# Attention key split and score matmuls, and the forget-gate bias operands, moved to full 128-row contractions

A Trainium2 kernel in Tile, reviewed for correctness before it was run.

## The reference

~~~python
import math
import jax, jax.numpy as jnp
from jax import lax
import numpy as np
D_MODEL = 1024
BATCH = 1
SEQ = 512
DEPTH = 2
HEAD_DIM = 64
BLOCK = 128
LRU_WIDTH = D_MODEL // 2
LRU_BLOCKS = 8
LRU_BLOCK = LRU_WIDTH // LRU_BLOCKS
CONV_WIDTH = 4
LRU_C = 8.0
FOX_HEADS = (D_MODEL // 2) // HEAD_DIM
DIL_HEADS = (D_MODEL // 2) // HEAD_DIM
DIL_PATTERN = ((128, 1), (512, 4), (2048, 16))
SWA_Q_HEADS = (D_MODEL // 2) // HEAD_DIM
SWA_KV_HEADS = 2
SWA_WINDOW = 128
MEM_LEN = 256
XA_HEADS = 4
XA_HEAD_DIM = D_MODEL // XA_HEADS
D_FF = 4 * D_MODEL
ROPE_THETA = 10000.0
EPS = 1e-6
N_EVEN = (DEPTH + 1) // 2
N_ODD = DEPTH // 2
FOX_W = FOX_HEADS * HEAD_DIM
DIL_W = DIL_HEADS * HEAD_DIM
SWA_QW = SWA_Q_HEADS * HEAD_DIM
SWA_KW = SWA_KV_HEADS * HEAD_DIM
AB_IN = 2 * LRU_WIDTH + 3 * FOX_W + FOX_HEADS
AB_MIX = LRU_WIDTH + FOX_W
CD_IN = 3 * DIL_W + SWA_QW + 2 * SWA_KW
CD_MIX = DIL_W + SWA_QW
kernel_name = "hybrid_rglru_fox_dilated_swa_trunk"
def rmsnorm(x, g):
    xf = x.astype(jnp.float32)
    y = xf * lax.rsqrt(jnp.mean(xf * xf, axis=-1, keepdims=True) + EPS)
    return (y * g.astype(jnp.float32)).astype(x.dtype)
def rope(x, pos):
    half = x.shape[-1] // 2
    inv = ROPE_THETA ** (-jnp.arange(half, dtype=jnp.float32) / half)
    ang = pos.astype(jnp.float32)[:, None] * inv[None, :]
    cos = jnp.cos(ang)[None, :, None, :]
    sin = jnp.sin(ang)[None, :, None, :]
    xf = x.astype(jnp.float32)
    x1, x2 = xf[..., :half], xf[..., half:]
    return jnp.concatenate([x1 * cos - x2 * sin, x2 * cos + x1 * sin], axis=-1).astype(x.dtype)
def causal_depthwise_conv(u, w, b):
    out = lax.conv_general_dilated(
        u, w[:, None, :].astype(u.dtype), window_strides=(1,),
        padding=[(CONV_WIDTH - 1, 0)], dimension_numbers=("NWC", "WIO", "NWC"),
        feature_group_count=u.shape[-1])
    return out + b.astype(u.dtype)
def _linear_recurrence_combine(e1, e2):
    a1, b1 = e1
    a2, b2 = e2
    return a1 * a2, a2 * b1 + b2
def rg_lru(u, w_a, b_a, w_i, b_i, lam):
    bsz, s, c = u.shape
    uf = u.astype(jnp.float32)
    ub = uf.reshape(bsz, s, LRU_BLOCKS, LRU_BLOCK)
    r = jax.nn.sigmoid(jnp.einsum("bsgc,gcd->bsgd", ub, w_a.astype(jnp.float32)).reshape(bsz, s, c) + b_a.astype(jnp.float32))
    i = jax.nn.sigmoid(jnp.einsum("bsgc,gcd->bsgd", ub, w_i.astype(jnp.float32)).reshape(bsz, s, c) + b_i.astype(jnp.float32))
    log_a = -LRU_C * r * jax.nn.softplus(-lam.astype(jnp.float32))
    a = jnp.exp(log_a)
    x_in = jnp.sqrt(-jnp.expm1(2.0 * log_a)) * (i * uf)
    _, h = lax.associative_scan(_linear_recurrence_combine, (a, x_in), axis=1)
    return h.astype(u.dtype)
def forgetting_attention(q, k, v, log_f):
    s_len = q.shape[1]
    scale = q.shape[-1] ** -0.5
    c = jnp.cumsum(log_f, axis=1).transpose(0, 2, 1)
    outs = []
    for blk in range(s_len // BLOCK):
        q0, q1 = blk * BLOCK, (blk + 1) * BLOCK
        sc = jnp.einsum("bqhd,bkhd->bhqk", q[:, q0:q1], k[:, :q1]).astype(jnp.float32) * scale
        bias = c[:, :, q0:q1, None] - c[:, :, None, :q1]
        mask = jnp.arange(q0, q1)[:, None] >= jnp.arange(q1)[None, :]
        p = jax.nn.softmax(jnp.where(mask, sc + bias, -jnp.inf), axis=-1)
        outs.append(jnp.einsum("bhqk,bkhd->bqhd", p, v[:, :q1].astype(jnp.float32)))
    return jnp.concatenate(outs, axis=1).astype(q.dtype)
def banded_partial(q, k, v, max_dist):
    n, l, hk, g, dh = q.shape
    nb = -(-l // BLOCK)
    lp = nb * BLOCK
    pad = lp - l
    qb = jnp.pad(q, ((0, 0), (0, pad), (0, 0), (0, 0), (0, 0))).reshape(n, nb, BLOCK, hk, g, dh)
    kp = jnp.pad(k, ((0, 0), (BLOCK, pad), (0, 0), (0, 0))).reshape(n, nb + 1, BLOCK, hk, dh)
    vp = jnp.pad(v, ((0, 0), (BLOCK, pad), (0, 0), (0, 0))).reshape(n, nb + 1, BLOCK, hk, dh)
    kb = jnp.concatenate([kp[:, :-1], kp[:, 1:]], axis=2)
    vb = jnp.concatenate([vp[:, :-1], vp[:, 1:]], axis=2)
    sc = jnp.einsum("nbqhgd,nbkhd->nbhgqk", qb, kb).astype(jnp.float32) * dh ** -0.5
    qpos = jnp.arange(BLOCK)[:, None] + BLOCK
    kpos = jnp.arange(2 * BLOCK)[None, :]
    dist = qpos - kpos
    blk = jnp.arange(nb)[:, None, None]
    valid = (dist >= 0) & (dist <= max_dist) & (blk * BLOCK - BLOCK + kpos >= 0)
    sc = jnp.where(valid[None, :, None, None], sc, -jnp.inf)
    m = jnp.max(sc, axis=-1)
    p = jnp.exp(sc - m[..., None])
    den = jnp.sum(p, axis=-1)
    num = jnp.einsum("nbhgqk,nbkhd->nbqhgd", p, vb.astype(jnp.float32)).reshape(n, lp, hk, g, dh)[:, :l]
    m = m.transpose(0, 1, 4, 2, 3).reshape(n, lp, hk, g)[:, :l]
    den = den.transpose(0, 1, 4, 2, 3).reshape(n, lp, hk, g)[:, :l]
    return num, m, den
def dilated_attention(q, k, v):
    bsz, s, h, dh = q.shape
    nums, ms, dens = [], [], []
    for window, dil in DIL_PATTERN:
        l = s // dil
        def to_classes(t):
            return t.reshape(bsz, l, dil, h, dh).transpose(0, 2, 1, 3, 4).reshape(bsz * dil, l, h, dh)
        num, m, den = banded_partial(to_classes(q)[:, :, :, None, :], to_classes(k), to_classes(v), window // dil)
        nums.append(num[:, :, :, 0].reshape(bsz, dil, l, h, dh).transpose(0, 2, 1, 3, 4).reshape(bsz, s, h, dh))
        ms.append(m[..., 0].reshape(bsz, dil, l, h).transpose(0, 2, 1, 3).reshape(bsz, s, h))
        dens.append(den[..., 0].reshape(bsz, dil, l, h).transpose(0, 2, 1, 3).reshape(bsz, s, h))
    m_tot = ms[0]
    for m in ms[1:]:
        m_tot = jnp.maximum(m_tot, m)
    num_tot = sum(nm * jnp.exp(m - m_tot)[..., None] for nm, m in zip(nums, ms))
    den_tot = sum(dn * jnp.exp(m - m_tot) for dn, m in zip(dens, ms))
    return (num_tot / den_tot[..., None]).astype(q.dtype)
def sliding_window_sink_attention(q, k, v, sink):
    bsz, s, hq, dh = q.shape
    hk = k.shape[2]
    g = hq // hk
    num, m, den = banded_partial(q.reshape(bsz, s, hk, g, dh), k, v, SWA_WINDOW - 1)
    sink_g = sink.astype(jnp.float32).reshape(hk, g)
    m2 = jnp.maximum(m, sink_g)
    w = jnp.exp(m - m2)
    out = num * w[..., None] / (den * w + jnp.exp(sink_g - m2))[..., None]
    return out.reshape(bsz, s, hq, dh).astype(q.dtype)
def mixer_rglru_fox(h, w_in, conv_w, conv_b, w_a, b_a, w_i, b_i, lam, b_f, w_out):
    bsz, s, _ = h.shape
    z = h @ w_in
    u, gate, q, k, v, f_logit = jnp.split(
        z, [LRU_WIDTH, 2 * LRU_WIDTH, 2 * LRU_WIDTH + FOX_W, 2 * LRU_WIDTH + 2 * FOX_W, 2 * LRU_WIDTH + 3 * FOX_W], axis=-1)
    y_a = rg_lru(causal_depthwise_conv(u, conv_w, conv_b), w_a, b_a, w_i, b_i, lam) * jax.nn.gelu(gate)
    log_f = jax.nn.log_sigmoid(f_logit.astype(jnp.float32) + b_f.astype(jnp.float32))
    shp = (bsz, s, FOX_HEADS, HEAD_DIM)
    y_b = forgetting_attention(q.reshape(shp), k.reshape(shp), v.reshape(shp), log_f).reshape(bsz, s, FOX_W)
    return jnp.concatenate([y_a, y_b], axis=-1) @ w_out
def mixer_dilated_swa(h, w_in, sink, w_out):
    bsz, s, _ = h.shape
    pos = jnp.arange(s)
    z = h @ w_in
    qc, kc, vc, qd, kd, vd = jnp.split(
        z, [DIL_W, 2 * DIL_W, 3 * DIL_W, 3 * DIL_W + SWA_QW, 3 * DIL_W + SWA_QW + SWA_KW], axis=-1)
    dshp = (bsz, s, DIL_HEADS, HEAD_DIM)
    y_c = dilated_attention(rope(qc.reshape(dshp), pos), rope(kc.reshape(dshp), pos), vc.reshape(dshp))
    kshp = (bsz, s, SWA_KV_HEADS, HEAD_DIM)
    y_d = sliding_window_sink_attention(rope(qd.reshape(bsz, s, SWA_Q_HEADS, HEAD_DIM), pos),
                                        rope(kd.reshape(kshp), pos), vd.reshape(kshp), sink)
    return jnp.concatenate([y_c.reshape(bsz, s, DIL_W), y_d.reshape(bsz, s, SWA_QW)], axis=-1) @ w_out
def memory_cross_attention(h, mem, g_mem, w_q, w_kv, w_o):
    bsz, s, _ = h.shape
    mem_n = rmsnorm(mem, g_mem)
    q = (h @ w_q).reshape(bsz, s, XA_HEADS, XA_HEAD_DIM)
    k, v = jnp.split(mem_n @ w_kv, 2, axis=-1)
    k = k.reshape(bsz, -1, XA_HEADS, XA_HEAD_DIM)
    v = v.reshape(bsz, -1, XA_HEADS, XA_HEAD_DIM)
    sc = jnp.einsum("bqhd,bkhd->bhqk", q, k).astype(jnp.float32) * XA_HEAD_DIM ** -0.5
    p = jax.nn.softmax(sc, axis=-1)
    o = jnp.einsum("bhqk,bkhd->bqhd", p, v.astype(jnp.float32)).astype(h.dtype)
    return o.reshape(bsz, s, D_MODEL) @ w_o
def squared_relu_mlp(h, w_up, w_down):
    return jnp.square(jax.nn.relu(h @ w_up)) @ w_down
def setup_inputs(seed: int = 0) -> dict:
    key = jax.random.key(seed)
    ks = iter(jax.random.split(key, 40))
    f32 = jnp.float32
    def nrm(shape, scale):
        return scale * jax.random.normal(next(ks), shape, f32)
    def gain(shape):
        return 1.0 + 0.05 * jax.random.normal(next(ks), shape, f32)
    a8 = jax.random.uniform(next(ks), (N_EVEN, LRU_WIDTH), f32, 0.9, 0.999)
    a0 = a8 ** (1.0 / LRU_C)
    lru_lambda = jnp.log(a0) - jnp.log1p(-a0)
    return {
        "x": nrm((BATCH, SEQ, D_MODEL), 1.0),
        "mem": nrm((BATCH, MEM_LEN, D_MODEL), 1.0),
        "ab_norm": gain((N_EVEN, D_MODEL)),
        "ab_w_in": nrm((N_EVEN, D_MODEL, AB_IN), D_MODEL ** -0.5),
        "ab_conv_w": nrm((N_EVEN, CONV_WIDTH, LRU_WIDTH), CONV_WIDTH ** -0.5),
        "ab_conv_b": nrm((N_EVEN, LRU_WIDTH), 0.05),
        "lru_w_a": nrm((N_EVEN, LRU_BLOCKS, LRU_BLOCK, LRU_BLOCK), LRU_BLOCK ** -0.5),
        "lru_b_a": nrm((N_EVEN, LRU_WIDTH), 0.05),
        "lru_w_i": nrm((N_EVEN, LRU_BLOCKS, LRU_BLOCK, LRU_BLOCK), LRU_BLOCK ** -0.5),
        "lru_b_i": nrm((N_EVEN, LRU_WIDTH), 0.05),
        "lru_lambda": lru_lambda,
        "fox_b_f": jax.random.uniform(next(ks), (N_EVEN, FOX_HEADS), f32, 1.0, 4.0),
        "ab_w_out": nrm((N_EVEN, AB_MIX, D_MODEL), AB_MIX ** -0.5),
        "cd_norm": gain((N_ODD, D_MODEL)),
        "cd_w_in": nrm((N_ODD, D_MODEL, CD_IN), D_MODEL ** -0.5),
        "cd_sink": nrm((N_ODD, SWA_Q_HEADS), 0.5),
        "cd_w_out": nrm((N_ODD, CD_MIX, D_MODEL), CD_MIX ** -0.5),
        "xa_norm": gain((DEPTH, D_MODEL)),
        "xa_mem_norm": gain((DEPTH, D_MODEL)),
        "xa_w_q": nrm((DEPTH, D_MODEL, D_MODEL), D_MODEL ** -0.5),
        "xa_w_kv": nrm((DEPTH, D_MODEL, 2 * D_MODEL), D_MODEL ** -0.5),
        "xa_w_o": nrm((DEPTH, D_MODEL, D_MODEL), D_MODEL ** -0.5),
        "mlp_norm": gain((DEPTH, D_MODEL)),
        "mlp_w_up": nrm((DEPTH, D_MODEL, D_FF), D_MODEL ** -0.5),
        "mlp_w_down": nrm((DEPTH, D_FF, D_MODEL), D_FF ** -0.5),
        "final_norm": gain((D_MODEL,)),
    }
def reference(x, mem, ab_norm, ab_w_in, ab_conv_w, ab_conv_b, lru_w_a, lru_b_a, lru_w_i, lru_b_i,
              lru_lambda, fox_b_f, ab_w_out, cd_norm, cd_w_in, cd_sink, cd_w_out,
              xa_norm, xa_mem_norm, xa_w_q, xa_w_kv, xa_w_o, mlp_norm, mlp_w_up, mlp_w_down, final_norm):
    h = x
    for layer in range(DEPTH):
        j = layer // 2
        if layer % 2 == 0:
            h = h + mixer_rglru_fox(rmsnorm(h, ab_norm[j]), ab_w_in[j], ab_conv_w[j], ab_conv_b[j],
                                    lru_w_a[j], lru_b_a[j], lru_w_i[j], lru_b_i[j], lru_lambda[j],
                                    fox_b_f[j], ab_w_out[j])
        else:
            h = h + mixer_dilated_swa(rmsnorm(h, cd_norm[j]), cd_w_in[j], cd_sink[j], cd_w_out[j])
        h = h + memory_cross_attention(rmsnorm(h, xa_norm[layer]), mem, xa_mem_norm[layer],
                                       xa_w_q[layer], xa_w_kv[layer], xa_w_o[layer])
        h = h + squared_relu_mlp(rmsnorm(h, mlp_norm[layer]), mlp_w_up[layer], mlp_w_down[layer])
    return rmsnorm(h, final_norm)
_drawn_inputs = setup_inputs
def setup_inputs(seed=0):
    import zlib
    import numpy as np
    out = dict(_drawn_inputs(seed))
    spreads = {}
    factors = {'lru_b_a': 8.0,
     'lru_b_i': 8.0,
     'cd_norm': 4.137,
     'cd_sink': 37.099,
     'xa_norm': 8.0,
     'xa_mem_norm': 5.948}
    for name, (base, spread) in spreads.items():
        noise = np.random.default_rng([zlib.crc32(name.encode()), seed]).standard_normal(out[name].shape)
        drawn = base * np.exp(spread * noise) if base else spread * noise
        out[name] = __import__('jax').numpy.asarray(drawn.astype(out[name].dtype))
    for name, factor in factors.items():
        out[name] = (out[name] * factor).astype(out[name].dtype)
    return out
~~~

## The kernel before

This version passed the check below.

Parts that the change does not touch are left out, as marked.

~~~python
import math
from contextlib import ExitStack
import numpy as np
import concourse.bass as bass
import concourse.tile as tile
from concourse import mybir
F32 = mybir.dt.float32
F32R = mybir.dt.float32r
BF16 = mybir.dt.bfloat16
AF = mybir.ActivationFunctionType
ALU = mybir.AluOpType
AX = mybir.AxisListType
PSUM = bass.MemoryType.PSUM
S = 512
D = 1024
MEM = 256
EPS = 1e-6
NEG = -1e30
_COLS = {}
_N = 0
for _name, _w in [
    ("ab_norm", 8), ("cd_norm", 8), ("xa_norm", 16), ("xa_mem_norm", 16), ("mlp_norm", 16),
# ... lines 23 to 27 left out
NPAR = _N
def build(ctx, tc, a):
    nc = tc.nc
    V, A, G, T, SY = nc.vector, nc.scalar, nc.gpsimd, nc.tensor, nc.sync
    cst = ctx.enter_context(tc.tile_pool(name="cst", bufs=1))
    big = ctx.enter_context(tc.tile_pool(name="big", bufs=1))
    wp = ctx.enter_context(tc.tile_pool(name="wp", bufs=3))
    wk = ctx.enter_context(tc.tile_pool(name="wk", bufs=1))
    sm = ctx.enter_context(tc.tile_pool(name="sm", bufs=4))
    psm = ctx.enter_context(tc.tile_pool(name="psm", bufs=4, space=PSUM))
    pss = ctx.enter_context(tc.tile_pool(name="pss", bufs=2, space=PSUM))
    pst = ctx.enter_context(tc.tile_pool(name="pst", bufs=1, space=PSUM))
    BUFS = {"hgh": 8, "hgl": 8, "acth": 8, "actl": 8, "qkh": 4, "qkl": 4, "v": 4,
            "kv": 8, "pth": 4, "ptl": 4}
    cnt = [0]
    def t2k(tag, dt=F32, shape=None):
        cnt[0] += 1
        return wk.tile(shape or [128, 512], dt, tag=tag, name=f"{tag}_{cnt[0]}", bufs=BUFS[tag])
# ... lines 46 to 48 left out
    def pmm():
        cnt[0] += 1
        return psm.tile([128, 512], F32, tag="mm", name=f"mm_{cnt[0]}", bufs=3)
    def psc():
        cnt[0] += 1
        return pss.tile([128, 512], F32, tag="s", name=f"s_{cnt[0]}", bufs=2)
    def ptr():
        cnt[0] += 1
        return pst.tile([128, 512], F32, tag="t", name=f"t_{cnt[0]}", bufs=2)
    def ppv():
        cnt[0] += 1
        return pst.tile([128, 512], F32, tag="pv", name=f"pv_{cnt[0]}", bufs=1)
    def small(w, tag="sm", bufs=6, dt=F32):
        cnt[0] += 1
        return sm.tile([128, w], dt, tag=f"{tag}{w}", name=f"{tag}_{cnt[0]}", bufs=bufs)
    par = cst.tile([128, NPAR], F32, name="par")
# ... lines 65 to 68 left out
    hT = big.tile([128, 8, S], F32, name="hT")
    started = []
    fraw = cst.tile([128, 8, 8], F32, name="fraw")
    first = wp.tile([128, 1024], F32, tag="wr", name="wr_first", bufs=2)
    for e in range(8):
# ... lines 74 to 76 left out
        if e in (0, 2):
            c = slice(e * 256, e * 256 + 512)
            SY.dma_start(out=first[:, c], in_=a["ab_w_in"][0][:, c])
    ident = cst.tile([128, 128], F32, name="ident")
    SY.dma_start(out=ident, in_=a["ident"])
    ones = cst.tile([128, 2], F32R, name="ones")
# ... lines 83 to 98 left out
    def merge(*lists):
        tot = [max(sum(s[0] for s in x), 1e-9) for x in lists]
        at = [0] * len(lists)
        done = [0.0] * len(lists)
        while True:
            left = [i for i in range(len(lists)) if at[i] < len(lists[i])]
            if not left:
# ... lines 106 to 117 left out
    def hi_lo(hi, lo, src, scale=None):
        if scale is None:
            A.activation(out=hi, in_=src, func=AF.Copy)
            V.tensor_tensor(out=lo, in0=src, in1=hi.bitcast(F32), op=ALU.subtract)
        else:
            A.activation(out=hi, in_=src, func=AF.Copy, scale=scale)
            V.scalar_tensor_tensor(out=lo, in0=src, scalar=scale, in1=hi.bitcast(F32),
                                   op0=ALU.mult, op1=ALU.subtract)
    def chunk(src):
        cnt[0] += 1
        i = cnt[0]
        started.append(i)
        with tc.high_priority(100 if len(started) > 4 else 0):
            raw = wp.tile([128, 1024], F32, tag="wr", name=f"wr_{i}", bufs=2)
            h = wp.tile([128, 1024], F32R, tag="wh", name=f"wh_{i}", bufs=3)
            lo = wp.tile([128, 1024], F32R, tag="wl", name=f"wl_{i}", bufs=3)
# ... lines 134 to 136 left out
    def mm3(ps, wh, wl, xh, xl, start, stop):
        T.matmul(ps, lhsT=wh, rhs=xh, start=start, stop=False)
        T.matmul(ps, lhsT=wh, rhs=xl, start=False, stop=False)
        T.matmul(ps, lhsT=wl, rhs=xh, start=False, stop=stop)
    def proj(src, xs, after, n=S, ks=range(8), need=(), give=(), bank=None):
        st = {}
        def f(k):
            def g():
                if not st:
                    st["ps"] = (bank or pmm)()[:, :n]
                    st["w"] = [c.rearrange("p (k m) -> p k m", k=8) for c in (src if type(src) is tuple else chunk(src))]
                h, lo = st["w"]
                mm3(st["ps"], h[:, k, :], lo[:, k, :], xs[k][0], xs[k][1], k == ks[0], k == ks[-1])
                if k == ks[-1]:
                    after(st["ps"])
            return g
        return [step(0.65 * n / S, f(k), need[k] if len(need) == 8 else need if k == ks[0] else (), give if k == ks[-1] else ()) for k in ks]
    def proj2(src, xs, k0, afters, need=(), banks=None):
        st = {}
# ... lines 156 to 168 left out
    def proj_v(srcs, xs, out, nb, store, give=()):
        st = {}
        def f(kk, k2):
            def g():
# ... lines 173 to 178 left out
                for b in range(nb):
                    c = slice(b * 128, (b + 1) * 128)
                    xh, xl = xs[k][0][:, c], xs[k][1][:, c]
                    T.matmul(st["ps"][b], lhsT=xh, rhs=h[:, k2, :], start=k == 0, stop=False)
                    T.matmul(st["ps"][b], lhsT=xh, rhs=lo[:, k2, :], start=False, stop=False)
                    T.matmul(st["ps"][b], lhsT=xl, rhs=h[:, k2, :], start=False, stop=k == 7)
                if k == 7:
                    for b in range(nb):
# ... lines 187 to 193 left out
    class Stats:
        def __init__(self, nb=4, late=False):
            cnt[0] += 1
            self.late = late
            self.nb, self.n, self.i = nb, nb * 128, cnt[0]
        def square(self, out, src, eng):
            if eng is A:
                A.activation(out=out, in_=src, func=AF.Square)
            else:
                eng.tensor_tensor(out=out, in0=src, in1=src, op=ALU.mult)
        def add(self, e, src, sq=A, eng=G):
            n = self.n
            if e == 0:
                self.ssq = wk.tile([128, S], F32, tag="ssq", name=f"ssq_{self.i}", bufs=1)[:, :n]
                self.square(self.ssq, src, sq)
            else:
                q = wk.tile([128, S], F32, tag="sq", name=f"sq_{self.i}_{e}", bufs=2)[:, :n]
# ... lines 211 to 215 left out
        def last(self, src, c):
# ... lines 217 to 219 left out
            q = wk.tile([128, S], F32, tag="sq", name=f"sq_{self.i}_{c}", bufs=2)[:, :n]
            V.tensor_tensor(out=q, in0=src, in1=src, op=ALU.mult)
            V.tensor_tensor(out=x[1], in0=q, in1=x[0].bitcast(F32), op=ALU.subtract)
            return x
        def rstd(self, b0=0, nb=None, more=()):
# ... lines 225 to 237 left out
    half_neg = cst.tile([128, 4], F32, name="half_neg")
    G.memset(half_neg, -0.5)
    def spread(r, nb=4):
        ps = ptr()
        for b in range(nb):
            T.matmul(ps[:, b * 128:(b + 1) * 128], lhsT=r[:, b:b + 1].to_broadcast([128, 128]),
                     rhs=ident, start=True, stop=True)
        return ps
    Rt = cst.tile([128, S], F32, name="Rt")
    def log1p_of(out, e, w, tag):
        d = small(w, tag=tag)
        V.tensor_scalar(out=d, in0=e, scalar1=2.0, scalar2=None, op0=ALU.add)
        V.reciprocal(out=d, in_=d)
        V.tensor_tensor(out=d, in0=d, in1=e, op=ALU.mult)
        d2 = small(w, tag=tag)
        V.tensor_tensor(out=d2, in0=d, in1=d, op=ALU.mult)
        acc = small(w, tag=tag)
        V.tensor_scalar(out=acc, in0=d2, scalar1=1.0 / 17, scalar2=1.0 / 15, op0=ALU.mult, op1=ALU.add)
        for n in (13, 11, 9, 7, 5, 3, 1):
            V.tensor_tensor(out=acc, in0=acc, in1=d2, op=ALU.mult)
            V.tensor_scalar(out=acc, in0=acc, scalar1=1.0 / n, scalar2=None, op0=ALU.add)
        V.tensor_tensor(out=acc, in0=acc, in1=d, op=ALU.mult)
        V.tensor_scalar(out=out, in0=acc, scalar1=2.0, scalar2=None, op0=ALU.mult)
    def abs_of(out, z, w, tag):
        V.tensor_scalar(out=out, in0=z, scalar1=-1.0, scalar2=None, op0=ALU.mult)
        V.tensor_tensor(out=out, in0=out, in1=z, op=ALU.max)
    def soft(p, i, ps, bias, dens, sink=None):
        w = bias.shape[1]
        nm = small(1, tag="nm")
        V.tensor_tensor_reduce(out=p, in0=ps[:, :w], in1=bias, scale=-0.125,
                               scalar=3.0e38 if sink is None else sink[1],
                               op0=ALU.add, op1=ALU.min, accum_out=nm)
        A.activation(out=p, in_=p, func=AF.Exp, scale=-1.0, bias=nm, accum_out=dens[:, i:i + 1])
        if sink is not None:
            es = small(1, tag="es")
            A.activation(out=es, in_=sink[0], func=AF.Exp, bias=nm)
            V.tensor_tensor(out=dens[:, i:i + 1], in0=dens[:, i:i + 1], in1=es, op=ALU.add)
        V.reciprocal(out=dens[:, i:i + 1], in_=dens[:, i:i + 1])
        G.tensor_scalar(out=p, in0=p, scalar1=dens[:, i:i + 1], scalar2=1.0, op0=ALU.mult, op1=ALU.mult)
    def to_pt(blocks, n):
        ps = ptr()
        for src, c in blocks:
            T.transpose(ps[:, c:c + 128], src, ident)
        h, lo = t2k("pth", F32R), t2k("ptl", F32R)
        hi_lo(h[:, :n], lo[:, :n], ps[:, :n])
        return h, lo
    def v_parts(t, src, scale=None):
        g = src.shape[1] // 64
        o = t.rearrange("p (g t c) -> p g t c", g=g, t=2)
        hi_lo(o[:, :, 0, :], o[:, :, 1, :], src.rearrange("p (g c) -> p g c", g=g), scale)
    lows = [0]
    def q_parts(f):
        x = (t2k("qkh", F32R), t2k("qkl", F32R))
        for hh in range(2):
            own, other = slice(64 * hh, 64 * hh + 64), slice(64 - 64 * hh, 128 - 64 * hh)
            A.activation(out=x[hh][own, :], in_=f[own, :], func=AF.Copy)
            V.tensor_tensor(out=x[hh][other, :], in0=f[own, :], in1=x[hh][own, :].bitcast(F32), op=ALU.subtract)
        return x
    def k_parts(f):
        x = (t2k("qkh", F32R), t2k("qkl", F32R))
        lows[0] += 1
        lo = t2k("acth" if lows[0] % 2 else "actl", F32R)
        for hh in range(2):
            own, other = slice(64 * hh, 64 * hh + 64), slice(64 - 64 * hh, 128 - 64 * hh)
            A.activation(out=x[hh][own, :], in_=f[own, :], func=AF.Copy)
            A.activation(out=x[hh][other, :], in_=f[own, :], func=AF.Copy)
            V.tensor_tensor(out=lo[own, :], in0=f[own, :], in1=x[hh][own, :].bitcast(F32), op=ALU.subtract)
        return (*x, lo)
    sums = {}
    def evac_head(y, hh, ps):
        t = t2k("kv")
        A.activation(out=t[0:64, :], in_=ps[64:128, :], func=AF.Copy)
        if hh == 0:
            sums["y"] = t2k("kv")
        o = sums["y"]
        V.tensor_tensor(out=o[64 * hh:64 * hh + 64, :], in0=ps[0:64, :], in1=t[0:64, :], op=ALU.add)
        if hh:
            hi_lo(y[0], y[1], sums.pop("y"))
    class Head:
        def __init__(self, name, hh, qk, vs, bias, y, mask_diag=None, window=False, sink=None, need_s=(),
                     need_v=(), give_s=(), give_y=()):
            self.name, self.need_s, self.need_v, self.give_s, self.give_y = name, need_s, need_v, give_s, give_y
            self.hh, self.qk, self.vs, self.bias, self.y = hh, qk, vs, bias, y
            self.mask, self.window, self.sink = mask_diag, window, sink
            self.k0 = [max(0, i - 1) if window else 0 for i in range(4)]
            self.w = [128 * (i + 1 - self.k0[i]) for i in range(4)]
            self.off = [sum(self.w[:i]) for i in range(4)]
        def score(self, i):
            if i == 3:
                cnt[0] += 1
                self.P = wk.tile([128, 1280], F32, tag="p", name=f"p_{cnt[0]}", bufs=2)
                self.den = small(4, tag="den", bufs=4)
                self.bias_of = self.bias()
            q, k = self.qk()
            rows = slice(64 * self.hh, 64 * self.hh + 64)
            w, ks = self.w[i], slice(self.k0[i] * 128, self.k0[i] * 128 + self.w[i])
            ps = psc()
            qc = slice(i * 128, (i + 1) * 128)
            hh = self.hh
            T.matmul(ps[:, :w], lhsT=q[hh][:, qc], rhs=k[hh][:, ks], start=True, stop=False)
            T.matmul(ps[:, :w], lhsT=q[hh][rows, qc], rhs=k[2][rows, ks], start=False, stop=self.mask is None)
            if self.mask is not None:
                T.matmul(ps[:, w - 128:w], lhsT=self.mask()[0], rhs=self.mask()[1], start=False, stop=True)
            soft(self.P[:, self.off[i]:self.off[i] + w], i, ps, self.bias_of(i), self.den, self.sink)
        def tr(self, j):
            if j == 3:
                self.pt = {}
            iq = range(j, min(4, j + 2) if self.window else 4)
            bl = []
            for i in iq:
                c = self.off[i] + (j - self.k0[i]) * 128
                bl.append((self.P[:, c:c + 128], (i - j) * 128))
            self.pt[j] = (*to_pt(bl, 128 * len(bl)), 128 * len(bl))
        def pv(self, j):
            if j == 3:
                self.po = ppv()
            h, lo, n = self.pt[j]
            v = self.vs(j)
            o = self.po[:, j * 128:j * 128 + n]
            kw = {"skip_group_check": True}
            T.matmul(o, lhsT=v, rhs=h[:, :n], start=(j == 3), stop=False, **kw)
            T.matmul(o, lhsT=v, rhs=lo[:, :n], start=False, stop=(j == 0), **kw)
            if j == 0:
                evac_head(self.y(), self.hh, self.po)
        def steps(self, prev):
            c = 2 / 2400.0
            s = [step(self.w[i] * c, lambda i=i: self.score(i), self.need_s if i == 3 else (),
                      [(("P", self.name, i), 6.5), *(self.give_s if i == 0 else ())]) for i in (3, 2, 1, 0)]
            if prev is None:
                return s
            t, p = prev.out_steps()
            return [t[0], s[0], t[1], p[0], s[1], t[2], p[1], s[2], t[3], p[2], s[3], p[3]]
        def out_steps(self):
            iq = [range(j, min(4, j + 2) if self.window else 4) for j in range(4)]
            t = [step(len(iq[j]) * 0.11, lambda j=j: self.tr(j), [("P", self.name, i) for i in iq[j]],
                      [(("T", self.name, j), 2.5)]) for j in (3, 2, 1, 0)]
            p = [step(len(iq[j]) * 128 * 2 / 2400.0, lambda j=j: self.pv(j), [("T", self.name, j), *self.need_v],
                      self.give_y if j == 0 else ()) for j in (3, 2, 1, 0)]
            return t, p
        def tail(self):
            t, p = self.out_steps()
            return [t[0], t[1], p[0], t[2], p[1], t[3], p[2], p[3]]
    def add_h(e, ps):
        V.tensor_tensor(out=hT[:, e, :], in0=hT[:, e, :], in1=ps, op=ALU.add)
    def new_h(e, gname, gi, hg, st):
        if gname is not None:
            hg.append(split_h(e, gname, gi + e))
        st.add(e, hT[:, e, :])
    def out_half(src, ys, half, then=None, need=(), late=None):
        def after(e):
            def f(ps):
                add_h(e, ps)
                if then is not None:
                    then(e)
            return f
# ... lines 393 to 407 left out
    def mixer0():
        st = Stats()
        hg = []
        fw = cst.tile([128, 8, 16], F32R, name="fw")
        w0 = tuple(wp.tile([128, 1024], F32R, tag=t, name=f"{t}_first", bufs=3) for t in ("wh", "wl"))
        for e in range(8):
            hg.append(split_h(e, "ab_norm", e))
            if e in (0, 2):
                c = slice(e * 256, e * 256 + 512)
                hi_lo(w0[0][:, c], w0[1][:, c], first[:, c])
            if e == 5:
                hi_lo(fw[:, :, 0:8], fw[:, :, 8:16], fraw)
                w1 = chunk(a["ab_w_in"][1])
        sp4 = cst.tile([128, 4], F32, name="sp4")
        sp8 = cst.tile([128, 4], F32, name="sp8")
# ... lines 423 to 448 left out
        def gate(b):
# ... lines 450 to 452 left out
            pa = pmm()
            mm3(pa, gw[0][:, b, :], gw[1][:, b, :], uh, ul, True, True)
            r, ii = t2k("acth"), t2k("actl")
            A.activation(out=r, in_=pa, func=AF.Sigmoid, bias=col("b_a", b))
            pi = pmm()
            mm3(pi, gw[0][:, 4 + b, :], gw[1][:, 4 + b, :], uh, ul, True, True)
            A.activation(out=ii, in_=pi, func=AF.Sigmoid, bias=col("b_i", b))
            V.tensor_tensor(out=ii, in0=ii, in1=uc, op=ALU.mult)
# ... lines 461 to 465 left out
        def recur():
# ... lines 467 to 479 left out
            for b in range(4):
                V.tensor_tensor(out=mv[b], in0=mv[b], in1=is_[b], op=ALU.mult)
                V.tensor_tensor_scan(out=mv[b], data0=rs_[b], data1=mv[b], initial=0.0, op0=ALU.mult, op1=ALU.add)
                V.tensor_tensor(out=mv[b], in0=mv[b], in1=gs[b], op=ALU.mult)
                y = (t2k("acth", F32R), t2k("actl", F32R))
                hi_lo(y[0], y[1], mv[b])
                ys.append(y)
        def stash(b):
            def f(ps):
                psu[b] = ps
            return f
        def u_proj(b, bank=None):
            return proj(a["ab_w_in"][b], hg, stash(b), bank=bank)
        fx = {}
        def f_proj():
            ps = pmm()
            for k in range(8):
                T.matmul(ps[:16, :], lhsT=fw[:, k, :], rhs=hg[k][0], start=(k == 0), stop=False)
                T.matmul(ps[:16, :], lhsT=fw[:, k, :], rhs=hg[k][1], start=False, stop=(k == 7))
            fx["t"] = t2k("kv")
            A.activation(out=fx["t"][:16, :], in_=ps[:16, :], func=AF.Copy)
        def f_log():
            with tc.high_priority(400):
                f_log_()
        def f_log_():
            ps = ptr()
            for b in range(4):
                T.transpose(ps[:, b * 16:(b + 1) * 16], fx["t"][:16, b * 128:(b + 1) * 128], ident[:16, :16])
            f2 = small(64, tag="f2", bufs=1)
            A.activation(out=f2, in_=ps[:, :64], func=AF.Copy)
            z = small(32, tag="f", bufs=6)
            f3 = f2.rearrange("p (b t h) -> p b t h", b=4, t=2)
            z3 = z.rearrange("p (b h) -> p b h", b=4)
            V.tensor_tensor(out=z3, in0=f3[:, :, 0, :], in1=f3[:, :, 1, :], op=ALU.add)
            V.tensor_tensor(out=z3, in0=z3, in1=st.r.rearrange("p (b o) -> p b o", o=1).to_broadcast([128, 4, 8]),
                            op=ALU.mult)
            bf = par[:, _COLS["b_f"]:_COLS["b_f"] + 8].rearrange("p (o h) -> p o h", o=1).to_broadcast([128, 4, 8])
            V.tensor_tensor(out=z3, in0=z3, in1=bf, op=ALU.add)
            az = small(32, tag="f", bufs=6)
            abs_of(az, z, 32, "f")
            A.activation(out=az, in_=az, func=AF.Exp, scale=-1.0)
            lf = small(32, tag="f", bufs=6)
            log1p_of(lf, az, 32, "f")
            V.scalar_tensor_tensor(out=lf, in0=z, scalar=0.0, in1=lf, op0=ALU.min, op1=ALU.subtract)
            fx["lf"] = tuple(small(32, tag=f"lf{i}", bufs=1, dt=F32R) for i in range(2))
            hi_lo(*fx["lf"], lf)
        ch = cst.tile([40, S], F32R, tag="chdm", name="ch")
        G.memset(ch.bitcast(F32), 0.0)
        self_ = cst.tile([40, 8], F32, name="self")
        sel = cst.tile([40, 8], F32R, name="sel")
        identb = cst.tile([128, 128], BF16, name="identb")
        cmask = cst.tile([128, 128], BF16, name="cmask")
        def consts():
            trif, tri_ = (wk.tile([128, 1280], t, tag="p", name=f"tri_{t}", bufs=2) for t in (F32, F32R))
            SY.dma_start(out=trif[:, :S], in_=a["tri"])
            V.tensor_copy(tri_[:, :S], trif[:, :S])
            fx["tri"] = tri_
            SY.dma_start(out=self_, in_=a["sel"])
            V.tensor_copy(sel, self_)
            V.tensor_copy(identb, ident)
            cmf = t2k("kv")[:, :128]
            SY.dma_start(out=cmf, in_=a["cmask"])
            V.tensor_copy(cmask, cmf)
        def f_sum():
            ps = pmm()
            for b in range(4):
                for i, part in enumerate(fx["lf"]):
                    T.matmul(ps[:8, b * 128:], lhsT=part[:, b * 8:(b + 1) * 8], rhs=fx["tri"][:, :S - b * 128],
                             start=(b == 0 and i == 0), stop=(b == 3 and i == 1))
            A.activation(out=ch[0:8, :], in_=ps[:8, :], func=AF.Copy, scale=-8.0)
            V.scalar_tensor_tensor(out=ch[32:40, :], in0=ps[:8, :], scalar=-8.0, in1=ch[0:8, :].bitcast(F32),
                                   op0=ALU.mult, op1=ALU.subtract)
        def bias(head):
            def f():
                ps = psc()
                T.matmul(ps, lhsT=sel[:, head:head + 1].to_broadcast([40, 128]), rhs=ch, start=True, stop=True)
                B = t2k("kv")
                A.activation(out=B, in_=ps, func=AF.Copy)
                return lambda i: B[:, :128 * (i + 1)]
            return f
        qks = {}
        def qk_proj(p):
            def after(c):
                def f(ps):
                    t = t2k("kv")
                    V.tensor_tensor(out=t, in0=ps, in1=Rt, op=ALU.mult)
                    qks.setdefault(p, []).append(k_parts(t) if c else q_parts(t))
                return f
            need = [("S", p - 2)] if p >= 2 else ()
            return [*proj(a["ab_w_in"][8 + p], hg, after(0), need=need, give=[(("q", p), 3.0)]),
                    *proj(a["ab_w_in"][12 + p], hg, after(1), give=[(("k", p), 3.0)])]
        vs = []
        run(proj(w0, hg, stash(0)))
        f_proj()
        for e in range(8):
            st.add(e, hT[:, e, :], sq=G, eng=V)
        run(proj(w1, hg, stash(1)))
        run(u_proj(2))
        softplus()
        consts()
        st.rstd()
        run(u_proj(3, psc))
        A.activation(out=Rt, in_=spread(st.r), func=AF.Copy)
        conv(0)
        conv(1)
        run(proj(a["ab_w_in"][4], hg, lambda ps: gelu_in(0, ps), bank=psc))
        f_log()
        conv(2)
        run(proj(a["ab_w_in"][5], hg, lambda ps: gelu_in(1, ps)))
        gate(0)
        gate(1)
        conv(3)
        run(proj(a["ab_w_in"][6], hg, lambda ps: gelu_in(2, ps)))
        gate(2)
        run(proj(a["ab_w_in"][7], hg, lambda ps: gelu_in(3, ps)))
        gate(3)
        run(qk_proj(0))
        def store(b, ps):
# ... lines 598 to 604 left out
        def y_of(p):
            def f():
                while len(yb) <= p:
                    yb.append((t2k("acth", F32R), t2k("actl", F32R)))
                return yb[p]
            return f
# ... lines 611 to 616 left out
    Rm = cst.tile([128, MEM], F32, name="Rm")
# ... lines 618 to 635 left out
    def mem_parts(li):
        out = []
        for e, m in mem_tiles():
            if e % 2 == 0:
                h, lo = pair_v()
            c = slice((e % 2) * MEM, (e % 2 + 1) * MEM)
            V.scalar_tensor_tensor(out=m, in0=m, scalar=col("xa_mem_norm", li * 8 + e), in1=Rm,
                                   op0=ALU.mult, op1=ALU.mult)
# ... lines 644 to 646 left out
    def cross(li, hg, st, mp):
        vv, ks, qs, sc, os_ = {0: [], 1: []}, {}, {}, {}, []
        def v_proj(hp):
            def store(b, ps):
# ... lines 651 to 656 left out
        def k_proj(h):
            def after(d):
                def f(ps):
                    if d == 0:
                        ks[h] = (t2k("kv", F32R), t2k("kv", F32R))
                    hi_lo(ks[h][0][:, d * MEM:(d + 1) * MEM], ks[h][1][:, d * MEM:(d + 1) * MEM], ps)
                return f
            return [x for d in range(2) for x in proj(a["xa_k"][li * 8 + 2 * h + d], mp, after(d), n=MEM,
                                                      give=[(("xk", h, d), 2.0)])]
        def q_proj(h, after_h=None):
            need = () if after_h is None else [("xP", after_h, 1)]
            def after(ps):
                q = (t2k("qkh", F32R), t2k("qkl", F32R))
# ... lines 670 to 679 left out
        def score(h, i2):
            def f():
                if i2 == 0:
                    cnt[0] += 1
                    Ps[h] = wk.tile([128, 1280], F32, tag="p", name=f"p_{cnt[0]}", bufs=2)
                (kh, kl), q = ks[h], qs[h]
                ps = psc()
                for i in (2 * i2, 2 * i2 + 1):
                    o = ps[:, (i % 2) * MEM:(i % 2 + 1) * MEM]
                    c = slice(i * 128, (i + 1) * 128)
                    for d in range(2):
                        kc = slice(d * MEM, (d + 1) * MEM)
                        mm3(o, q[d][0][:, c], q[d][1][:, c], kh[:, kc], kl[:, kc], d == 0, d == 1)
                mx = small(2, tag="mx")
# ... lines 694 to 696 left out
                for i in (2 * i2, 2 * i2 + 1):
                    c = slice((i % 2) * MEM, (i % 2 + 1) * MEM)
                    A.activation(out=Ps[h][:, i * MEM:(i + 1) * MEM], in_=ps[:, c], func=AF.Exp,
                                 scale=sc["p"][:, i:i + 1], bias=mx[:, i % 2:i % 2 + 1],
# ... lines 701 to 711 left out
        def pv(h, d):
            def f():
                po = ppv()
                vc = slice((h % 2) * 256 + d * 128, (h % 2) * 256 + (d + 1) * 128)
                for m in range(2):
                    v = vv[h // 2][m]
                    mm3(po, v[0][:, vc], v[1][:, vc], PTs[h, m][0], PTs[h, m][1], m == 0, m == 1)
                o = (t2k("acth", F32R), t2k("actl", F32R))
                hi_lo(o[0], o[1], po)
                os_.append(o)
# ... lines 722 to 744 left out
    def mlp(li, hg, st0, gname, gi, st):
        nhg = []
        end = gname is None
        def after_up(qd, f, hid):
            def fn(ps):
# ... lines 750 to 753 left out
                else:
                    tg = ("qkh", "qkl") if qd % 2 else ("acth", "actl")
                    h, lo = t2k(tg[0], F32R), t2k(tg[1], F32R)
                if end and qd == 3:
# ... lines 758 to 761 left out
                else:
                    A.activation(out=h, in_=r, func=AF.Square)
                    V.tensor_tensor(out=r, in0=r, in1=r, op=ALU.mult)
                V.tensor_tensor(out=lo, in0=r, in1=h.bitcast(F32), op=ALU.subtract)
                hid.append((h, lo))
            return fn
# ... lines 768 to 795 left out
    def finish(src, hid, st):
        w = chunk(src)
        out = a["out"].rearrange("(e p) s -> p e s", p=128)
        for i in range(2):
            c = slice(i * 256, (i + 1) * 256)
            x = [(h[:, c], lo[:, c]) for h, lo in hid]
            def after(ps, c=c, i=i):
# ... lines 803 to 808 left out
        for i in range(2):
            c = slice(i * 256, (i + 1) * 256)
            for e in range(8):
                (G if e in (2, 5) else V).tensor_tensor(out=hT[:, e, c], in0=hT[:, e, c], in1=Rt[:, c], op=ALU.mult)
                if e % 2:
                    (SY if e % 4 == 1 else A).dma_start(out=out[:, e - 1:e + 1, c], in_=hT[:, e - 1:e + 1, c])
    def mixer1(hg, st):
        ready.clear()
        cosR = cst.tile([128, S], F32, name="cosR")
        SY.dma_start(out=cosR, in_=a["cos"])
        sinR = cst.tile([128, S], F32, name="sinR")
        SY.dma_start(out=sinR, in_=a["sin"])
        dm = cst.tile([128, S], F32, tag="chdm", name="dm")
        SY.dma_start(out=dm, in_=a["dmask"])
        sw = cst.tile([128, 256], F32, name="sw")
# ... lines 824 to 854 left out
        def v_proj(c, dst):
# ... lines 856 to 859 left out
            def tok():
# ... lines 861 to 863 left out
                if c == 13:
                    for i in range(2):
                        dst.append(wk.tile([128, S], F32R, tag="sq", name=f"vd_{i}", bufs=2))
# ... lines 867 to 873 left out
        def y_of(p):
            def f():
                if p not in ys:
                    ys[p] = (t2k("acth", F32R), t2k("actl", F32R))
                return ys[p]
            return f
        heads = []
        for p in range(4):
            for hh in range(2):
                head = p + 4 * hh
                heads.append(Head((p, hh, "d"), hh, lambda p=p: (qk[f"d{p}"], qk["kd"]),
                                  lambda j, hh=hh: vd[j // 2][:, (j % 2 * 2 + hh) * 128:(j % 2 * 2 + hh + 1) * 128],
                                  lambda: lambda i: sw[:, 0 if i else 128:], y_of(4 + p), window=True,
                                  sink=(col("sink", head), nsink[:, head:head + 1]),
                                  need_s=[("qk", f"d{p}"), ("qk", "kd")], need_v=[("v", 13)],
                                  give_s=[(("S", f"d{p}"), 0.5)], give_y=[(("y", 4 + p), 4.0)] if hh else ()))
        for h in range(8):
            p = h // 2
# ... lines 892 to 938 left out
            st, hg1, wo2 = mixer1(hg, st)
        hg = hg1
        run(wo2[1])
        mp = mem_parts(li)
        os_, last = cross(li, hg, st, mp)
        st, hg2 = Stats(), []
        def after_o(e):
            def f(ps):
                add_h(e, ps)
                new_h(e, "mlp_norm", li * 8, hg2, st)
            return f
        need = [[("xo", k // 2, k % 2)] for k in range(8)]
        wo = [proj(a["xa_w_o"][li * 8 + e], os_, after_o(e), need=need) for e in range(8)]
        merge(last, [*wo[0][:6], *wo[1][:6]])
        run([*wo[0][6:], *wo[1][6:]])
        for e in range(2, 8):
            run(wo[e])
        st2 = Stats(late=li == 1)
        hg = mlp(li, hg2, st, "cd_norm" if li == 0 else None, 0, st2)
        st = st2
def _by_col(w):
    n = w.shape[1]
    return w.reshape(8, 128, n // 128, 128).transpose(2, 1, 0, 3).reshape(n // 128, 128, 1024)
def _by_row(w):
    return w.reshape(4, 2, 128, 512).transpose(0, 2, 1, 3).reshape(4, 128, 1024)
def _by_half(w):
    return w.reshape(2, 4, 128, 4, 2, 128).transpose(0, 3, 2, 4, 1, 5).reshape(8, 128, 1024)
def _cols(v):
    return np.asarray(v).reshape(-1, 128).T
def _consts():
    s = np.arange(S)
    inv = (10000.0 ** (-np.arange(32, dtype=np.float32) / np.float32(32))).astype(np.float32)
    ang = (s.astype(np.float32)[None, :] * inv[:, None]).astype(np.float32).astype(np.float64)
    cos, sin = np.cos(ang).astype(np.float32), np.sin(ang).astype(np.float32)
    q = np.arange(128)[:, None]
    k = np.arange(512)[None, :]
    d = 384 + q - k
    c = ((d >= 0) & (d <= 128)).astype(int) + ((d >= 0) & (d % 4 == 0)) + ((d >= 0) & (d % 16 == 0))
    dmask = np.where(c > 0, 8.0 * np.log(np.maximum(c, 1)), NEG).astype(np.float32)
    d2 = 128 + q - np.arange(256)[None, :]
    smask = np.where((d2 >= 0) & (d2 <= 127), 0.0, NEG).astype(np.float32)
    cmask = np.where(q >= np.arange(128)[None, :], 0.0, NEG).astype(np.float32)
    sel = np.zeros((40, 8), np.float32)
    for h in range(8):
        sel[h, h] = sel[32 + h, h] = 1.0
    return {
        "ident": np.eye(128, dtype=np.float32),
        "cos": np.concatenate([cos] * 4, 0),
        "sin": np.concatenate([-sin, sin, -sin, sin], 0),
        "dmask": dmask, "smask": smask, "cmask": cmask, "sel": sel,
        "tri": (k >= q).astype(np.float32),
    }
def kernel(**x):
    import concourse.bacc as bacc
    from concourse.bass_utils import run_bass_kernel_spmd as run
    x = {k: np.asarray(v) for k, v in x.items()}
    w_in = x["ab_w_in"][0]
    cd = x["cd_w_in"][0]
    order = np.concatenate([np.arange(h * 64, h * 64 + 64) for p in range(4) for h in (p, p + 4)])
    qd = cd[:, 1536:2048][:, order]
    cd_out = x["cd_w_out"][0]
    cd_out = np.concatenate([cd_out[:512], cd_out[512:][order]], 0)
    lru = np.zeros((128, 8, 128), np.float32)
    for i, w in enumerate((x["lru_w_a"][0], x["lru_w_i"][0])):
        for g in range(8):
            r = (g % 2) * 64
            lru[r:r + 64, i * 4 + g // 2, r:r + 64] = w[g]
    par = np.zeros((128, NPAR), np.float32)
    def put(name, v):
        par[:, _COLS[name]:_COLS[name] + v.shape[1]] = v
    put("ab_norm", _cols(x["ab_norm"]))
    put("cd_norm", _cols(x["cd_norm"]))
    put("xa_norm", _cols(x["xa_norm"]))
    put("xa_mem_norm", _cols(x["xa_mem_norm"]))
    put("mlp_norm", _cols(x["mlp_norm"]))
    put("final_norm", _cols(x["final_norm"]))
    put("conv_w", _cols(x["ab_conv_w"]))
    put("conv_b", _cols(x["ab_conv_b"]))
    put("b_a", _cols(x["lru_b_a"]))
    put("b_i", _cols(x["lru_b_i"]))
    put("lam", _cols(x["lru_lambda"]))
    put("b_f", np.broadcast_to(x["fox_b_f"], (128, 8)))
    put("sink", np.broadcast_to(x["cd_sink"], (128, 8)))
    arrays = {
        "xT": x["x"][0].T,
# ... lines 1024 to 1040 left out
    arrays = {f"in_{k}": np.ascontiguousarray(v) for k, v in arrays.items()}
    nc = bacc.Bacc("TRN2", target_bir_lowering=False, num_devices=1)
    aps = {}
    for k, v in arrays.items():
        aps[k[3:]] = nc.dram_tensor(k, v.shape, mybir.dt.from_np(v.dtype), kind="ExternalInput").ap()
    aps["out"] = nc.dram_tensor("out_0", (D, S), F32, kind="ExternalOutput").ap()
# ... lines 1047 to 1051 left out
~~~

## The change

Every score and bias matmul is to contract over all 128 partitions instead of 64 or 40. `k_parts` now builds, for each of the pair's two heads, a tile holding the low part of the key in both partition halves. One matmul against the stacked hi/lo query then yields hi·lo plus lo·lo, so the row-sliced matmul at partition 0 or 64 disappears. `ch`, `self_` and `sel` grow to 128 rows padded with zeros, so the bias broadcast also uses the whole array.

~~~diff
--- before.py
+++ after.py
@@ -284,9 +284,8 @@
     def v_parts(t, src, scale=None):
         g = src.shape[1] // 64
         o = t.rearrange("p (g t c) -> p g t c", g=g, t=2)
         hi_lo(o[:, :, 0, :], o[:, :, 1, :], src.rearrange("p (g c) -> p g c", g=g), scale)
-    lows = [0]
     def q_parts(f):
         x = (t2k("qkh", F32R), t2k("qkl", F32R))
         for hh in range(2):
             own, other = slice(64 * hh, 64 * hh + 64), slice(64 - 64 * hh, 128 - 64 * hh)
@@ -294,16 +293,16 @@
             V.tensor_tensor(out=x[hh][other, :], in0=f[own, :], in1=x[hh][own, :].bitcast(F32), op=ALU.subtract)
         return x
     def k_parts(f):
         x = (t2k("qkh", F32R), t2k("qkl", F32R))
-        lows[0] += 1
-        lo = t2k("acth" if lows[0] % 2 else "actl", F32R)
+        lo = (t2k("acth", F32R), t2k("actl", F32R))
         for hh in range(2):
             own, other = slice(64 * hh, 64 * hh + 64), slice(64 - 64 * hh, 128 - 64 * hh)
             A.activation(out=x[hh][own, :], in_=f[own, :], func=AF.Copy)
             A.activation(out=x[hh][other, :], in_=f[own, :], func=AF.Copy)
-            V.tensor_tensor(out=lo[own, :], in0=f[own, :], in1=x[hh][own, :].bitcast(F32), op=ALU.subtract)
-        return (*x, lo)
+            for r in (own, other):
+                V.tensor_tensor(out=lo[hh][r, :], in0=f[own, :], in1=x[hh][own, :].bitcast(F32), op=ALU.subtract)
+        return x, lo
     sums = {}
     def evac_head(y, hh, ps):
         t = t2k("kv")
         A.activation(out=t[0:64, :], in_=ps[64:128, :], func=AF.Copy)
@@ -328,15 +327,14 @@
                 self.P = wk.tile([128, 1280], F32, tag="p", name=f"p_{cnt[0]}", bufs=2)
                 self.den = small(4, tag="den", bufs=4)
                 self.bias_of = self.bias()
             q, k = self.qk()
-            rows = slice(64 * self.hh, 64 * self.hh + 64)
             w, ks = self.w[i], slice(self.k0[i] * 128, self.k0[i] * 128 + self.w[i])
             ps = psc()
             qc = slice(i * 128, (i + 1) * 128)
             hh = self.hh
-            T.matmul(ps[:, :w], lhsT=q[hh][:, qc], rhs=k[hh][:, ks], start=True, stop=False)
-            T.matmul(ps[:, :w], lhsT=q[hh][rows, qc], rhs=k[2][rows, ks], start=False, stop=self.mask is None)
+            T.matmul(ps[:, :w], lhsT=q[hh][:, qc], rhs=k[0][hh][:, ks], start=True, stop=False)
+            T.matmul(ps[:, :w], lhsT=q[hh][:, qc], rhs=k[1][hh][:, ks], start=False, stop=self.mask is None)
             if self.mask is not None:
                 T.matmul(ps[:, w - 128:w], lhsT=self.mask()[0], rhs=self.mask()[1], start=False, stop=True)
             soft(self.P[:, self.off[i]:self.off[i] + w], i, ps, self.bias_of(i), self.den, self.sink)
         def tr(self, j):
@@ -522,12 +520,12 @@
             log1p_of(lf, az, 32, "f")
             V.scalar_tensor_tensor(out=lf, in0=z, scalar=0.0, in1=lf, op0=ALU.min, op1=ALU.subtract)
             fx["lf"] = tuple(small(32, tag=f"lf{i}", bufs=1, dt=F32R) for i in range(2))
             hi_lo(*fx["lf"], lf)
-        ch = cst.tile([40, S], F32R, tag="chdm", name="ch")
+        ch = cst.tile([128, S], F32R, tag="chdm", name="ch")
         G.memset(ch.bitcast(F32), 0.0)
-        self_ = cst.tile([40, 8], F32, name="self")
-        sel = cst.tile([40, 8], F32R, name="sel")
+        self_ = cst.tile([128, 8], F32, name="self")
+        sel = cst.tile([128, 8], F32R, name="sel")
         identb = cst.tile([128, 128], BF16, name="identb")
         cmask = cst.tile([128, 128], BF16, name="cmask")
         def consts():
             trif, tri_ = (wk.tile([128, 1280], t, tag="p", name=f"tri_{t}", bufs=2) for t in (F32, F32R))
@@ -551,9 +549,9 @@
                                    op0=ALU.mult, op1=ALU.subtract)
         def bias(head):
             def f():
                 ps = psc()
-                T.matmul(ps, lhsT=sel[:, head:head + 1].to_broadcast([40, 128]), rhs=ch, start=True, stop=True)
+                T.matmul(ps, lhsT=sel[:, head:head + 1].to_broadcast([128, 128]), rhs=ch, start=True, stop=True)
                 B = t2k("kv")
                 A.activation(out=B, in_=ps, func=AF.Copy)
                 return lambda i: B[:, :128 * (i + 1)]
             return f
@@ -977,9 +975,9 @@
     dmask = np.where(c > 0, 8.0 * np.log(np.maximum(c, 1)), NEG).astype(np.float32)
     d2 = 128 + q - np.arange(256)[None, :]
     smask = np.where((d2 >= 0) & (d2 <= 127), 0.0, NEG).astype(np.float32)
     cmask = np.where(q >= np.arange(128)[None, :], 0.0, NEG).astype(np.float32)
-    sel = np.zeros((40, 8), np.float32)
+    sel = np.zeros((128, 8), np.float32)
     for h in range(8):
         sel[h, h] = sel[32 + h, h] = 1.0
     return {
         "ident": np.eye(128, dtype=np.float32),
~~~

## The check

The check is the build for the chip, then a run in the instruction-level simulator with its race detector on. The run must end, and the outputs must be finite and agree with the reference within bounds. The ways it can end:

A. it passes
B. a data race: two accesses to the same memory (SBUF, PSUM or DRAM) that nothing orders, a PSUM bank conflict among them
C. a semaphore race: a wait that different increments can meet, or an increment or clear that is not ordered with a wait and can change what the wait sees
D. deadlock or hang: instructions wait on each other for ever, whether the build finds the cycle, the simulator stops, or the run times out
E. NaN or inf turns up in an output or on the way
F. wrong values: finite, but they differ from the reference by more than the check allows
G. a read of memory that was never written or still holds another tile's data, or an access out of bounds
H. the build refuses the kernel: no space, an operand or instruction that the hardware rules do not allow, or a check of the builder such as low-precision accumulation
I. the chip stops the program with an error

## The review, before the run

**Slots of `acth` and `actl` (8 each): the main risk.** `k_parts` took one slot, alternating between the tags; it now takes one of each: `lo = (t2k("acth", F32R), t2k("actl", F32R))`. Live tiles per tag, in code order:

- mixer0, LRU part: the gates hold four `r` (acth) and four `ii` (actl). In `recur`, `y` for block b is created after the scan that last reads `rs_[b]` and after the product that reads `is_[b]`. If these lists hold the gate tiles, old and new together stay at four.
- mixer0, FoX part: the low keys of pair p are last read by the scores of head (p,1). `yb[p]` is first written in `evac_head` at `hh == 1`, after those scores. Each pair therefore holds a low key or a `yb`, never both, so at most four. The total is 8 of 8.
- Tightest moment: four LRU `y`, `yb[0]`, `yb[1]`, and the low keys of pairs 2 and 3, which is 8. `yb[2]` follows the release of pair 2's low key, so it is still 8.
- At most two pairs are in flight anyway. Each takes two of the four `qkh` slots, and `need = [("S", p - 2)]` holds pair p back.
- mixer1: `kd`'s low part lives through all windowed heads, beside at most `y4..y6`. `y7` is written after the last windowed score, so this group holds four. The dilated pairs add at most four by the same exclusion, for a total of 8.
- `cross` and the MLP use these tags in other phases.

The fit is exact, with no slack. The open point is the lines left out: another `actl` user between `qk_proj(0)` and the end of `recur` (the tags of `mv` and `gs` are not shown) could overflow, because the first low key used to go to `acth` only. That could be a build-time slot deadlock.

**Score algebra.** `q[hh]` holds hi(q) in its own rows and lo(q) in the other rows. `k[0][hh]` holds hi(k) in both halves, giving hi·hi + lo·hi. `k[1][hh]` now holds lo(k) in both halves, giving hi·lo + lo·lo. The old code dropped lo·lo, so the new sum is closer to fp32.

**Return shape.** `return x, lo` matches `k[0][hh]` and `k[1][hh]`. FoX heads get it through `qks`, windowed heads through `qk["kd"]`. No visible line still uses `k[2]`, `rows` or `lows`.

**Initialisation.** `for r in (own, other)` over both heads fills all 128 rows of both low tiles. `G.memset(ch.bitcast(F32), 0.0)` covers the taller `ch`; rows 0–7 and 32–39 are then overwritten. `sel` is copied from a fully loaded `self_`, whose host array is now `np.zeros((128, 8))`. Padding contributes 0·0, not NaN.

**Partition starts.** In the new subtraction both inputs start at `own`; only the output moves to `other`. The Trainium skill's VectorE page ties its hang to two SBUF inputs in different quadrants, which does not occur. `q_parts` already writes across halves this way.

**PSUM.** The score group still opens with `start=True` and closes on the second matmul or the mask matmul, over the same columns. No bank or slot count changes. Mixing 64-row and 128-row matmuls in a score group is gone.

**SBUF space.** A tile of 40 partitions already reserved its bytes on all 128, so `ch`, `sel` and `self_` cost nothing more. `ch` and `dm` share `chdm` at 2 KiB; `dm` waits for the last bias matmul. `acth` and `actl` keep their sizes.

**Ordering.** There are no manual semaphores. Tile orders the ScalarE copies, VectorE subtractions and matmuls through the tiles.

**Dtypes and shapes.** The low tiles are F32R written by VectorE, as before. `to_broadcast([128, 128])` matches the 128-row `ch`.

Least trust: the exactly full `acth`/`actl` rings in mixer0.

A 0.79, B 0.02, C 0.01, D 0.11, E 0.01, F 0.02, G 0.01, H 0.03, I 0.00

Forecast: A.

## The result

The version passed the check. It also gave the right result on a Trainium2 chip.

## Which parts matter

Each of these was run through the same check:

- the change without its part at lines 288 to 288 (from `lows = [0]`) of the kernel before: passed the check
- the change without its part at lines 555 to 981 (from `T.matmul(ps, lhsT=sel[:, head:head + 1].to_broadcast([40, 128]), rhs=c`) of the kernel before: was refused by the build ("AssertionError: in_.size() = 320, out.size() = 1024 in_.shape = (40, 8), out.shape = (128, 8) /   line 1046, in kernel: build(ctx, tc, aps) /   line 923, in build: heads, ya, yb, qk_proj = mixer0()")

## Why

The version passed the check and gave the right result on the chip. The two runs with a part left out touch only the edges of the change. The rest of this account is read from the code.

**The 128-row bias operands.** `ch`, `self_`, `sel` and the host array must have the same height. One run put back `sel = np.zeros((40, 8), np.float32)` and `to_broadcast([40, 128])` and kept the 128-row tiles. The build refused it: "in_.size() = 320, out.size() = 1024". Those sizes are 40·8 and 128·8, which fits `SY.dma_start(out=self_, in_=a["sel"])`. The build stopped there, so what a 40-row broadcast of a 128-row `sel` would do is not run.

With the heights agreed, the padding rows must add nothing: finite in both operands and zero in at least one. `G.memset(ch.bitcast(F32), 0.0)` writes all 128 rows before rows 0–7 and 32–39 are overwritten. `V.tensor_copy(sel, self_)` copies a tile that the DMA filled completely. A memset of only the first 40 rows would leave the rest never written, and the bias matmul would read them all the same, whatever the weight (not run).

**The low-key tiles.** The second score matmul now contracts `q[hh][:, qc]` with `k[1][hh][:, ks]` over all rows, so both halves must hold data. `for r in (own, other)` writes rows 0–63 and 64–127 of each `lo[hh]`. Without `other`, half of each tile would be read without that tile having been written there (not run).

**The sum.** Query tile `hh` has hi in its own rows and lo in the others. Against `k[0][hh]`, with hi(k) in both halves, it gives hi·hi + lo·hi. Against `k[1][hh]`, with lo(k) in both halves, it gives hi·lo + lo·lo. The old code left out lo·lo. The return shape `return x, lo` agrees with the indices `k[0][hh]` and `k[1][hh]`.

**The slots.** `acth` and `actl` have 8 each, and `k_parts` now takes one of each. A slot is taken at the first write. For a FoX pair, `yb[p]` is first written by `hi_lo(y[0], y[1], sums.pop("y"))` at `hh == 1`, after the last score that reads that pair's low key. A pair therefore holds one slot per tag at a time, at most four in all.

The LRU branch adds four: a gate tile or its `y`, if `rs_` and `is_` are the gate tiles. That makes 8 of 8 in the lines shown. In mixer1, `kd` with `y4` to `y6`, and later `y7` in place of `kd`, make four, and the dilated pairs make four more if their code, which is partly left out, follows the FoX pattern.

If 8 is the peak, one slot fewer would make some tile wait for a release. Whether that only delays or locks up depends on the merged order (not run).

**The vector writes across halves.** In the new subtraction both inputs start at `own`; only the output may start at `other`. `q_parts` already wrote this way in the version that passed before.

**Not settled.** The run that kept `lows = [0]` passed, but in the lines shown nothing in the new version reads `lows`, so it tells nothing about slots or sums. No run varied the slot counts. The count of 8 depends on lines left out, such as the tags of `mv` and `gs` and the merge order. The pass shows that the slots sufficed, not that 8 is the true peak.

## On a chip

The chip run gave the right result, so the values are confirmed there for that run; no timing is shown. The Trainium skill's "VectorE: DVE Perf Modes" page describes a hang that an instruction whose two SBUF inputs start in different quadrants can cause together with a later VectorE instruction, and the code shows that the new subtraction does not have that form.

## The review in hindsight

The forecast of A was right. The deciding step was the count per tag at first write: "Each pair therefore holds a low key or a `yb`, never both, so at most four." It turned a doubled demand from `k_parts` into 8 of 8 and did not stop at the suspicion that two tiles replace one.

The second was the check that every newly contracted row is written: the loop over `own` and `other`, the memset of the taller `ch`, and the fully loaded `self_`. The review also named the host array's height beside the tile's. The refused run shows that this pairing is necessary.

Its remaining doubt, another user of `actl` around `recur`, was marked as resting on lines not shown. The pass answers it only in outcome. No real flaw stands out.

## What to carry to other kernels

When an on-chip tile is made taller and a DMA loads the whole of it, grow the host array in the same change, and check that every added row that is read gets written. Here the tile at 128 rows with the array at 40 was refused by the build on a size mismatch. When a left-out part still passes, check whether anything reads it: in the lines shown nothing reads the kept `lows`, so its pass gave no evidence on the rest. For a VectorE instruction that writes into the other partition half, check that its two SBUF inputs start in the same quadrant.
